# A change to a kernel

A Trainium2 kernel in Tile for eight cores. Each change is traced through the code before it is run; then its result is given, and at the end why.

## The inputs

From the reference program:

~~~python
D_MODEL = 1024
BATCH = 1
SEQ = 512
DEPTH = 1
HEAD_DIM = 64
MIX_WIDTH = D_MODEL
DIFF_VDIM = 2 * HEAD_DIM
DIFF_HEADS = (MIX_WIDTH // 2) // DIFF_VDIM
SB_HEADS = (MIX_WIDTH // 2) // HEAD_DIM
DIFF_QK = DIFF_HEADS * 2 * HEAD_DIM
DIFF_V = DIFF_HEADS * DIFF_VDIM
SB_W = SB_HEADS * HEAD_DIM
IN_COLS = 2 * DIFF_QK + DIFF_V + 3 * SB_W
Q_BLOCK = 128
N_GROUPS = 4
EXPERTS_PER_GROUP = 8
TOP_K_IN_GROUP = 2
D_EXPERT = 256
N_MOD = 6
EPS = 1e-6
kernel_name = "hymba_diff_stickbreak_hmoe_block"
_drawn_inputs = setup_float32
def setup_float32(seed: int = 0) -> dict:
    key = jax.random.key(0)
    ks = jax.random.split(key, 24)
    f32 = jnp.float32
    L, D, d = DEPTH, D_MODEL, HEAD_DIM
    G, E, F = N_GROUPS, EXPERTS_PER_GROUP, D_EXPERT
    nrm = lambda k, shape, s: jax.random.normal(k, shape, f32) * s
    return {
        "x": nrm(ks[0], (BATCH, SEQ, D), 1.0),
        "c": nrm(ks[1], (BATCH, D), 1.0),
        "w_ada": nrm(ks[2], (L, D, N_MOD * D), 0.5 * D ** -0.5),
        "b_ada": nrm(ks[3], (L, N_MOD * D), 0.02),
        "g_attn": 1.0 + nrm(ks[4], (L, D), 0.05),
        "w_in": nrm(ks[5], (L, D, IN_COLS), D ** -0.5),
        "q_norm_g": 1.0 + nrm(ks[6], (L, d), 0.05),
        "k_norm_g": 1.0 + nrm(ks[7], (L, d), 0.05),
        "lambda_q1": nrm(ks[8], (L, d), 0.1),
        "lambda_k1": nrm(ks[9], (L, d), 0.1),
        "lambda_q2": nrm(ks[10], (L, d), 0.1),
        "lambda_k2": nrm(ks[11], (L, d), 0.1),
        "diff_out_g": 1.0 + nrm(ks[12], (L, DIFF_VDIM), 0.05),
        "sb_out_g": 1.0 + nrm(ks[13], (L, d), 0.05),
        "w_out": nrm(ks[14], (L, MIX_WIDTH, D), MIX_WIDTH ** -0.5),
        "g_ffn": 1.0 + nrm(ks[15], (L, D), 0.05),
        "w_group": nrm(ks[16], (L, D, G), D ** -0.5),
        "b_group": nrm(ks[17], (L, G), 0.01),
        "w_erouter": nrm(ks[18], (L, G, D, E), D ** -0.5),
        "b_expert": nrm(ks[19], (L, G, E), 0.01),
        "w1": nrm(ks[20], (L, G, E, D, F), D ** -0.5),
        "w3": nrm(ks[21], (L, G, E, D, F), D ** -0.5),
        "w2": nrm(ks[22], (L, G, E, F, D), F ** -0.5),
    }
def setup_float32(seed=0):
    import zlib
    import numpy as np
    out = dict(_drawn_inputs(seed))
    spreads = {}
    factors = {'g_attn': 3.439,
     'q_norm_g': 6.832,
     'k_norm_g': 7.317,
     'lambda_q1': 4.368,
     'lambda_k1': 8.0,
     'lambda_q2': 8.0,
     'diff_out_g': 5.338,
     'sb_out_g': 4.548,
     'g_ffn': 3.164,
     'b_group': 8.0,
     'b_expert': 8.0}
    for name, (base, spread) in spreads.items():
        noise = np.random.default_rng([zlib.crc32(name.encode()), seed]).standard_normal(out[name].shape)
        drawn = base * np.exp(spread * noise) if base else spread * noise
        out[name] = __import__('jax').numpy.asarray(drawn.astype(out[name].dtype))
    for name, factor in factors.items():
        out[name] = (out[name] * factor).astype(out[name].dtype)
    return out
def setup_inputs():
    return {k: jnp.asarray(v).astype(jnp.bfloat16) for k, v in setup_float32(0).items()}
~~~

## The kernel

This version passes the check below.

~~~python
import numpy as np
import ml_dtypes
import concourse.bass as bass
from concourse import mybir
BF = mybir.dt.bfloat16
F32 = mybir.dt.float32
F32R = mybir.dt.float32r
AF = mybir.ActivationFunctionType
ALU = mybir.AluOpType
AX = mybir.AxisListType
GROUPS = [list(range(8))]
NEG = -1.0e30
EPS = 1e-6
CAP = 64
SYNC_DEP = mybir.DependencyInfo(mybir.DependencyClass.Sync, mybir.DependencyReason.DATA)
def input_shard_spec():
    e = (None, ("core_a", "core_b"), "hbm", None, None)
    return {"w1": e, "w3": e, "w2": e}
def _alibi():
    s = np.arange(512)
    t = np.zeros((8, 2, 512))
    for r in range(8):
        slope = 2.0 ** (-2.0 * (r // 2 + 1))
        t[r, 0] = slope * 128 * (s // 128)
        t[r, 1] = slope * (s % 128)
    return t.astype(ml_dtypes.bfloat16)
def kernel(tc, ins, outs):
    nc = tc.nc
    V, S, G, T, SP = nc.vector, nc.scalar, nc.gpsimd, nc.tensor, nc.sync
    pid = nc.partition_id()
    alibi_d = nc.inline_tensor(_alibi(), name="alibi_tab")
    with tc.sbuf_pool(name="sb", bufs=1) as P, tc.psum_pool(name="ps", bufs=7) as PP, tc.psum_pool(name="pw", bufs=1) as PW:
        pools = [P]
        def sb(name, shape, dt=F32):
            return pools[-1].tile(shape, dt, name=name)
        def keep(name, shape, dt=F32):
            return P.tile(shape, dt, name=name)
        def bank(name, dt=F32, n=512):
            return PP.tile([128, n], dt, name=name, tag="bank")
        warm_ps = PW.tile([128, 512], F32, name="warm_ps")
        def keep_warm(n):
            for _ in range(n):
                T.matmul(warm_ps[:], zerob[:, 0:128], warm_rhs[:], start=True, stop=True)
        def after(inst, earlier, why):
            tc.add_manual_dep(inst.ins, earlier.ins.name, SYNC_DEP, reason=why)
        def exchange(out_ap, in_ap, stream=None, **how):
            red = "reduce" in how
            with tc.collective(replica_groups=GROUPS, shared_ins=[in_ap] if red else [], shared_outs=[out_ap], sems=1, stream=stream) as cc:
                (recv,) = cc.sems
                inc = cc.remote_dma_broadcast_einops(out_ap, in_ap, remote_sem=recv, **how)
                cc.wait_inc(recv, inc, acquire=[out_ap], acquire_for_writing=[in_ap] if red else [])
        phase_a = tc.sbuf_pool(name="pa", bufs=1)
        pools.append(phase_a.__enter__())
        cin = keep("cin", [8, 128], BF)
        SP.dma_start(out=cin[:], in_=ins["c"].rearrange("o (k p) -> (o k) p", p=128))
        wada = ins["w_ada"][0]
        wada1 = sb("wada1", [128, 8, 256], BF)
        S.dma_start(out=wada1[:], in_=wada.rearrange("(k p) (j c) -> p k j c", p=128, c=256)[:, :, bass.ds(pid, 1), :].rearrange("p k o c -> p k (o c)"))
        rows = keep("rows", [96, 128], BF)
        V.memset(rows[:], 0.0)
        S.dma_start(out=rows[8:16, :], in_=ins["g_attn"].rearrange("o (k p) -> (o k) p", p=128))
        S.dma_start(out=rows[24:72, :], in_=ins["b_ada"].rearrange("o (k p) -> (o k) p", p=128))
        x = sb("x", [128, 4, 1024], BF)
        xsrc = ins["x"][0].rearrange("(b p) d -> p b d", p=128)
        SP.dma_start(out=x[:, 0:2, :], in_=xsrc[:, 0:2, :])
        SP.dma_start(out=x[:, 2:4, :], in_=xsrc[:, 2:4, :])
        SP.dma_start(out=rows[72:73, 0:64], in_=ins["q_norm_g"][:, :])
        SP.dma_start(out=rows[73:74, 0:64], in_=ins["k_norm_g"][:, :])
        W = sb("W", [128, 8, 448], BF)
        w64 = ins["w_in"][0].rearrange("(k p) (j c) -> p k j c", p=128, c=64)
        w128 = ins["w_in"][0].rearrange("(k p) (j c) -> p k j c", p=128, c=128)
        head = pid // 2
        def colchunk(view, idx):
            return view[:, :, bass.ds(idx, 1), :].rearrange("p k o c -> p k (o c)")
        wload = []
        for i, (c0, c1, view, idx) in enumerate((
            (0, 64, w64, pid + 8), (64, 128, w64, pid + 32), (128, 192, w64, pid), (192, 256, w64, pid + 24),
            (256, 384, w128, head + 8), (384, 448, w64, pid + 40),
        )):
            wload.append(SP.dma_start(out=W[:, :, c0:c1], in_=colchunk(view, idx)))
        onesf = keep("onesf", [128, 128])
        V.memset(onesf[:], 1.0)
        ones = keep("ones", [128, 128], BF)
        V.memset(ones[:], 1.0)
        ones_neg = keep("ones_neg", [128, 128], BF)
        V.memset(ones_neg[:], -1.0)
        zerob = keep("zerob", [128, 128], BF)
        V.memset(zerob[:], 0.0)
        warm_rhs = keep("warm_rhs", [128, 512], BF)
        V.memset(warm_rhs[:], 0.0)
        onesr = keep("onesr", [128, 2], F32R)
        V.tensor_copy(onesr[:], onesf[:, 0:2])
        mhalf = keep("mhalf", [128, 4])
        V.memset(mhalf[:], -0.5)
        epst = keep("epst", [128, 1])
        V.memset(epst[:], EPS)
        colscale = keep("colscale", [128, 1])
        V.memset(colscale[:], 1.0)
        V.memset(colscale[64:128, :], 0.125)
        rows2 = keep("rows2", [16, 128], BF)
        V.memset(rows2[:], 0.0)
        gvec = keep("gvec", [128, 1])
        V.memset(gvec[:], 1.0)
        dummy = keep("dummy", [1, 8])
        behind = []
        def made(name, src, fill, op, base, cm, step, dt=BF):
            t = keep(name, [128, 128], dt)
            inst = G.affine_select(out=t[:], in_=src[:], pattern=[[step, 128]], compare_op=op, fill=fill, base=base, channel_multiplier=cm)
            if behind:
                after(inst, behind[0], "GpSimd is free for the exchange")
            return t
        ident = made("ident", ones, 0.0, ALU.is_equal, 0, 1, -1)
        identf = made("identf", onesf, 0.0, ALU.is_equal, 0, 1, -1, F32)
        ordered = tc.manual_schedule(engines={mybir.EngineType.PE, mybir.EngineType.Activation, mybir.EngineType.DVE})
        ordered.__enter__()
        S.activation(dummy[:, 0:1], epst[0:1, :], AF.Silu)
        keep_warm(4)
        cT_ps = bank("cvec_ps", BF)
        T.transpose(cT_ps[:, 0:8], cin[:], ident[0:8, 0:8])
        sc_f = sb("sc_f", [128, 8])
        S.activation(sc_f[:], cT_ps[:, 0:8], AF.Silu)
        cs = sb("cs", [128, 8, 2], BF)
        V.tensor_copy(cs[:, :, 0], sc_f[:])
        V.tensor_tensor(cs[:, :, 1], sc_f[:], cs[:, :, 0], ALU.subtract)
        def ada(w, m_count, name):
            ps = bank(name + "_ps")
            for m in range(m_count):
                for k in range(8):
                    T.matmul(ps[:, 2 * m:2 * m + 2], w[:, k, m * 128:(m + 1) * 128], cs[:, k, :], start=(k == 0), stop=(k == 7))
            mine = sb(name + "_mine", [128, m_count])
            last = V.tensor_reduce(mine[:], ps[:, 0:2 * m_count].rearrange("p (m t) -> p m t", t=2), axis=AX.X, op=ALU.add)
            return mine, last
        keep_warm(4)
        m1, m1_inst = ada(wada1, 2, "ada1")
        keep_warm(2)
        mod1 = sb("mod1", [128, 8, 2])
        exchange(mod1[:], m1[:], repeat="R p f -> S p R f")
        for d in wload[2:]:
            after(d, m1_inst, "keep the queue short for the exchange")
        behind.append(m1_inst)
        mask_k = made("mask_k", zerob, NEG, ALU.is_gt, 0, -1, 1)
        tri_neg = made("tri_neg", ones_neg, 0.0, ALU.is_ge, 0, 1, -1)
        mask_q = made("mask_q", zerob, NEG, ALU.is_ge, 0, 1, -1)
        tri_lt = made("tri_lt", ones, 0.0, ALU.is_gt, 0, -1, 1)
        hsel = keep("hsel", [128, 2, 4, 16])
        behind_hsel = G.affine_select(out=hsel[:], in_=onesf[:].rearrange("p (a j q) -> p a j q", a=2, j=4), pattern=[[-16, 2], [-32, 4], [-1, 16]], compare_op=ALU.is_equal, fill=0.0, base=0, channel_multiplier=1)
        after(behind_hsel, m1_inst, "GpSimd is free for the exchange")
        psel = keep("psel", [128, 8, 16], BF)
        behind_psel = G.affine_select(out=psel[:], in_=ones[:].rearrange("p (r q) -> p r q", q=16), pattern=[[-16, 8], [-1, 16]], compare_op=ALU.is_equal, fill=0.0, base=0, channel_multiplier=1)
        after(behind_psel, m1_inst, "GpSimd is free for the exchange")
        psum16 = keep("psum16", [128, 16])
        V.tensor_reduce(psum16[:], psel[:].rearrange("p r q -> p q r"), axis=AX.X, op=ALU.add)
        rsum = keep("rsum", [128, 4, 64], BF)
        V.memset(rsum[:], 0.0)
        for b in range(4):
            G.tensor_copy(rsum[:, b, b * 16:(b + 1) * 16], psum16[:])
        iota1 = keep("iota1", [128, CAP], BF)
        G.iota(iota1[:], [[1, CAP]], base=1, channel_multiplier=0, allow_small_or_imprecise_dtypes=True)
        sel8f = keep("sel8f", [8, 8, 128], BF)
        behind_sel8f = G.affine_select(out=sel8f[:], in_=onesf[0:8, 0:1].unsqueeze(2).to_broadcast([8, 8, 128]), pattern=[[-1, 8], [0, 128]], compare_op=ALU.is_equal, fill=0.0, base=0, channel_multiplier=1)
        after(behind_sel8f, m1_inst, "GpSimd is free for the exchange")
        wada2 = sb("wada2", [128, 8, 512], BF)
        SP.dma_start(out=wada2[:], in_=wada.rearrange("(k p) (j c) -> p k j c", p=128, c=512)[:, :, bass.ds(pid + 4, 1), :].rearrange("p k o c -> p k (o c)"))
        late = []
        al = keep("al", [2, 512], BF)
        late.append(SP.dma_start(out=al[:], in_=alibi_d[bass.ds(pid, 1), :, :].rearrange("o a s -> (o a) s")))
        lamr = keep("lamr", [1, 4, 64], BF)
        for j, nm in enumerate(("lambda_q1", "lambda_k1", "lambda_q2", "lambda_k2")):
            late.append(SP.dma_start(out=lamr[:, j, :], in_=ins[nm][:, :]))
        xo = keep("xo", [64, 1024], BF)
        xq = ins["x"][0].rearrange("(b q p) d -> q b p d", q=8, p=16)
        for b in range(4):
            late.append(SP.dma_start(out=xo[b * 16:(b + 1) * 16, :], in_=xq[bass.ds(pid, 1), b, :, :].rearrange("o p d -> (o p) d")))
        late.append(SP.dma_start(out=rows2[0:8, :], in_=ins["g_ffn"].rearrange("o (k p) -> (o k) p", p=128)))
        late.append(SP.dma_start(out=rows2[8:9, :], in_=ins["diff_out_g"][:, :]))
        late.append(SP.dma_start(out=rows2[9:10, 0:64], in_=ins["sb_out_g"][:, :]))
        late.append(SP.dma_start(out=rows2[9:10, 64:128], in_=ins["sb_out_g"][:, :]))
        brow = keep("brow", [1, 36], BF)
        late.append(SP.dma_start(out=brow[:, 0:4], in_=ins["b_group"][:, :]))
        late.append(SP.dma_start(out=brow[:, 4:36], in_=ins["b_expert"].rearrange("o g e -> o (g e)")))
        Wr = keep("Wr", [128, 8, 36], BF)
        late.append(SP.dma_start(out=Wr[:, :, 0:4], in_=ins["w_group"][0].rearrange("(k p) e -> p k e", p=128)))
        for g in range(4):
            late.append(SP.dma_start(out=Wr[:, :, 4 + 8 * g:12 + 8 * g], in_=ins["w_erouter"][0, g].rearrange("(k p) e -> p k e", p=128)))
        for d in late:
            after(d, m1_inst, "keep the queue short for the exchange")
        wout = keep("wout", [128, 8, 1024], BF)
        w1s = [keep(f"w1_{e}", [128, 8, 256], BF) for e in range(4)]
        w3s = [keep(f"w3_{e}", [128, 8, 256], BF) for e in range(4)]
        w2s = [keep(f"w2_{e}", [128, 2, 1024], BF) for e in range(4)]
        xT = sb("xT", [128, 8, 512], BF)
        junk = wada1[:, 0:4, :].rearrange("p k c -> p (k c)")
        junk2 = wada1[:, 4:8, :].rearrange("p k c -> p (k c)")
        ssq = sb("ssq", [128, 4])
        for hf in range(2):
            for kq in range(2):
                tp = bank("xT_ps", BF, 1024)
                for k in range(4):
                    for b in range(2):
                        T.transpose(tp[:, k * 256 + b * 128:k * 256 + (b + 1) * 128], x[:, hf * 2 + b, (kq * 4 + k) * 128:(kq * 4 + k + 1) * 128], ident[:])
                dst = xT[:, kq * 4:kq * 4 + 4, hf * 256:(hf + 1) * 256]
                src = tp[:].rearrange("p (k t) -> p k t", t=256)
                if kq:
                    S.copy(dst, src)
                else:
                    V.tensor_copy(dst, src)
        rT_ps = bank("rT_ps", BF)
        T.transpose(rT_ps[:, 0:96], rows[:], ident[0:96, 0:96])
        rT = keep("rT", [128, 96])
        V.tensor_copy(rT[:], rT_ps[:, 0:96])
        def over_rows(r, n):
            return r.unsqueeze(2).to_broadcast([128, r.shape[1], n])
        m1f = sb("m1f", [128, 16])
        V.tensor_tensor(m1f[:], mod1[:].rearrange("p r f -> p (r f)"), rT[:, 24:40], ALU.add)
        sh_a = m1f[:, 0:8]
        Ga = sb("Ga", [128, 8])
        V.scalar_tensor_tensor(Ga[:], m1f[:, 8:16], 1.0, rT[:, 8:16], op0=ALU.add, op1=ALU.mult)
        Wh = sb("Wh", [128, 8, 256], BF)
        Wl = sb("Wl", [128, 8, 256], BF)
        Wv = sb("Wv", [128, 8, 2, 192], BF)
        def modulated(hi, lo, src, k):
            S.activation(hi, src, AF.Copy, scale=Ga[:, k:k + 1])
            return V.scalar_tensor_tensor(lo, src, Ga[:, k:k + 1], hi, op0=ALU.mult, op1=ALU.subtract)
        def modulated_qk(g):
            cols = slice(g * 128, (g + 1) * 128)
            for k in range(8):
                modulated(Wh[:, k, cols], Wl[:, k, cols], W[:, k, cols], k)
        modulated_qk(0)
        for b in range(4):
            if b % 2 == 0:
                S.activation(junk, x[:, b, :], AF.Square, accum_out=ssq[:, b:b + 1])
            else:
                V.scalar_tensor_tensor(junk2, x[:, b, :], 1.0, x[:, b, :], op0=ALU.mult, op1=ALU.mult, accum_out=ssq[:, b:b + 1])
        rsx = keep("rsx", [128, 4])
        V.tensor_scalar(rsx[:], ssq[:], 1.0 / 1024, EPS, op0=ALU.mult, op1=ALU.add)
        G.tensor_tensor(rsx[:], rsx[:], mhalf[:], ALU.pow)
        diag = sb("diag", [128, 4, 128])
        G.tensor_tensor(diag[:], identf[:].unsqueeze(1).to_broadcast([128, 4, 128]), over_rows(rsx[:], 128), ALU.mult)
        shs = sb("shs", [128, 8, 2], BF)
        G.tensor_copy(shs[:, :, 0], sh_a)
        G.tensor_tensor(shs[:, :, 1], sh_a, shs[:, :, 0], ALU.subtract)
        modulated_qk(1)
        S.activation(dummy[:, 1:2], Wh[0:1, 7, 255:256], AF.Softplus)
        rbc_ps = bank("rbc_ps")
        rbc = sb("rbc", [128, 512])
        big = []
        for hf in range(2):
            big.append(SP.dma_start(out=wout[:, :, hf * 512:(hf + 1) * 512], in_=ins["w_out"][0].rearrange("(k p) d -> p k d", p=128)[:, :, hf * 512:(hf + 1) * 512]))
        for e in range(4):
            big.append(SP.dma_start(out=w1s[e][:], in_=ins["w1"][0, 0, e].rearrange("(k p) f -> p k f", p=128)))
            big.append(SP.dma_start(out=w3s[e][:], in_=ins["w3"][0, 0, e].rearrange("(k p) f -> p k f", p=128)))
        for e in range(4):
            big.append(SP.dma_start(out=w2s[e][:], in_=ins["w2"][0, 0, e].rearrange("(k p) f -> p k f", p=128)))
        for d in big:
            after(d, m1_inst, "keep the queue short for the exchange")
        qk_ps = [bank("qk_ps0"), bank("qk_ps1")]
        V.scalar_tensor_tensor(gvec[0:64, :], rT[0:64, 72:73], 0.125, rT[0:64, 73:74], op0=ALU.mult, op1=ALU.mult)
        bqk = [sb(f"bqk{g}", [128, 1]) for g in range(2)]
        qf = sb("qf", [128, 512])
        kf = sb("kf", [64, 512])
        kz = sb("kz", [128, 512])
        G.memset(kz[0:64, :], 0.0)
        kn = sb("kn", [128, 512])
        G.memset(kn[64:128, :], 0.0)
        rqk = [sb(f"rqk{g}", [128, 4]) for g in range(2)]
        raw = [sb(f"qk_raw{g}", [128, 512]) for g in range(2)]
        sq = [sb(f"qk_sq{g}", [64, 512], F32R) for g in range(2)]
        def project(g, ks):
            for k in ks:
                T.matmul(qk_ps[g][:], Wh[:, k, g * 128:(g + 1) * 128], xT[:, k, :], start=(k == 0), stop=False)
                T.matmul(qk_ps[g][:], Wl[:, k, g * 128:(g + 1) * 128], xT[:, k, :], start=False, stop=(k == 7))
        def bias(g):
            ps = bank("bias_ps")
            for k in range(8):
                T.matmul(ps[:, 0:2], W[:, k, g * 128:(g + 1) * 128], shs[:, k, :], start=(k == 0), stop=(k == 7))
            V.tensor_reduce(bqk[g][:], ps[:, 0:2], axis=AX.X, op=ALU.add)
            if g:
                V.tensor_scalar(bqk[1][:], bqk[1][:], colscale[:], None, op0=ALU.mult)
        def evac_qk(g):
            if g:
                V.scalar_tensor_tensor(raw[1][:], qk_ps[1][:], colscale[:], rbc[:], op0=ALU.mult, op1=ALU.mult)
                V.tensor_scalar(qf[:], raw[1][:], bqk[1][:], None, op0=ALU.add)
            else:
                V.tensor_tensor(raw[0][:], qk_ps[0][:], rbc[:], ALU.mult)
                V.tensor_scalar(kf[:], raw[0][0:64, :], bqk[0][0:64, :], gvec[0:64, :], op0=ALU.add, op1=ALU.mult)
                V.tensor_scalar(kz[64:128, :], raw[0][64:128, :], bqk[0][64:128, :], None, op0=ALU.add)
            S.activation(sq[g][:], raw[g][0:64, :], AF.Square, bias=bqk[g][0:64, :])
        def stats(g):
            ps = bank("ss_ps")
            for b in range(4):
                T.matmul(ps[:, 2 * b:2 * b + 2], sq[g][:, b * 128:(b + 1) * 128], onesr[0:64, :], start=True, stop=True)
            V.tensor_scalar(rqk[g][:], ps[:, 0:8:2], 1.0 / 64, EPS, op0=ALU.mult, op1=ALU.add)
            G.tensor_tensor(rqk[g][:], rqk[g][:], mhalf[:], ALU.pow)
        def modulated_v(ks):
            for k in ks:
                S.activation(Wv[:, k, 0, :], W[:, k, 256:448], AF.Copy, scale=Ga[:, k:k + 1])
        project(0, range(8))
        project(1, range(3))
        for b in range(4):
            T.matmul(rbc_ps[:, b * 128:(b + 1) * 128], onesf[:], diag[:, b, :], start=True, stop=True)
        S.copy(rbc[:], rbc_ps[:])
        modulated_v(range(4))
        project(1, range(3, 5))
        bias(0)
        bias(1)
        lp = keep("lp", [1, 2, 64])
        V.tensor_tensor(lp[:], lamr[:, 0:4:2, :], lamr[:, 1:4:2, :], ALU.mult)
        lsum = keep("lsum", [1, 2])
        V.tensor_reduce(lsum[:], lp[:], axis=AX.X, op=ALU.add)
        evac_qk(0)
        project(1, range(5, 8))
        bv_ps = bank("bv_ps")
        for k in range(8):
            T.matmul(bv_ps[0:2, 0:192], shs[:, k, :], W[:, k, 256:448], start=(k == 0), stop=(k == 7))
        stats(0)
        modulated_v(range(4, 8))
        evac_qk(1)
        al_ps = bank("al_ps")
        T.matmul(al_ps[:], ones[0:2, :], al[:], start=True, stop=True)
        m2, m2_inst = ada(wada2, 4, "ada2")
        mod2 = keep("mod2", [128, 8, 4])
        exchange(mod2[:], m2[:], repeat="R p f -> S p R f")
        dg = sb("dg", [128, 4, 128])
        V.tensor_tensor(dg[:], identf[:].unsqueeze(1).to_broadcast([128, 4, 128]), over_rows(rqk[0][:], 128), ALU.mult)
        bv2 = sb("bv2", [2, 192])
        V.tensor_copy(bv2[:], bv_ps[0:2, 0:192])
        def low_v(ks):
            for k in ks:
                V.scalar_tensor_tensor(Wv[:, k, 1, :], W[:, k, 256:448], Ga[:, k:k + 1], Wv[:, k, 0, :], op0=ALU.mult, op1=ALU.subtract)
        zt = [bank("z_ps0"), bank("z_ps1"), bank("z_ps2")]
        zreg = [zt[0][:, 0:512], zt[1][:, 0:384], zt[2][:, 0:256], zt[2][:, 256:384]]
        def z_scores(kb):
            T.matmul(zreg[kb], kz[:, kb * 128:(kb + 1) * 128], qf[:, kb * 128:512], start=(kb < 3), stop=True, skip_group_check=(kb == 3))
            T.matmul(zreg[kb][:, 0:128], ident[:], mask_k[:], start=False, stop=True, skip_group_check=True)
        z_scores(0)
        rk_ps = bank("rk_ps")
        for b in range(4):
            T.matmul(rk_ps[0:64, b * 128:(b + 1) * 128], onesf[:, 0:64], dg[:, b, :], start=True, stop=True)
        low_v(range(2))
        V.tensor_tensor(kn[0:64, :], kf[:], rk_ps[0:64, :], ALU.mult)
        z_scores(1)
        stats(1)
        z_scores(2)
        z_scores(3)
        alr = sb("alr", [128, 4, 128])
        alm = sb("alm", [128, 4, 128])
        V.tensor_copy(alr[:].rearrange("p b k -> p (b k)"), al_ps[:])
        G.tensor_tensor(alm[:], alr[:], mask_q[:].unsqueeze(1).to_broadcast([128, 4, 128]), ALU.add)
        spf, sph, spl = [], [], []
        for kb in range(4):
            f = sb(f"spf{kb}", [128, 512 - kb * 128])
            S.activation(f[:], zreg[kb], AF.Softplus)
            spf.append(f)
        low_v(range(2, 8))
        def split_sp(kb):
            w = 512 - kb * 128
            hi = sb(f"sph{kb}", [128, w], BF)
            lo = sb(f"spl{kb}", [128, w], BF)
            S.copy(hi[:], spf[kb][:])
            G.tensor_tensor(lo[:], spf[kb][:], hi[:], ALU.subtract)
            sph.append(hi)
            spl.append(lo)
        S.activation(lsum[:], lsum[:], AF.Exp)
        nl = keep("nl", [1, 1])
        order = (3, 2, 1, 0)
        s_ps = {}
        for qb in order:
            w = (qb + 1) * 128
            s_ps[qb] = bank("s_ps")
            T.matmul(s_ps[qb][:, 0:w], qf[:, qb * 128:w], kn[:, 0:w], start=True, stop=True)
        prs, rls = {}, {}
        def softmax(qb):
            w = (qb + 1) * 128
            ps = s_ps[qb]
            s_ = sb(f"s{qb}", [128, w])
            rq = rqk[1][:, qb:qb + 1]
            if qb:
                V.scalar_tensor_tensor(s_[:, 0:qb * 128], ps[:, 0:qb * 128], rq, alr[:, 0:qb, :].rearrange("p b k -> p (b k)"), op0=ALU.mult, op1=ALU.add)
            V.scalar_tensor_tensor(s_[:, qb * 128:w], ps[:, qb * 128:w], rq, alm[:, qb, :], op0=ALU.mult, op1=ALU.add)
            nm = sb(f"nm{qb}", [128, 1])
            V.tensor_reduce(nm[:], s_[:], axis=AX.X, op=ALU.max, negate=True)
            pr = sb(f"pr{qb}", [128, w])
            l = sb(f"l{qb}", [128, 1])
            S.activation(pr[:], s_[:], AF.Exp, bias=nm[:], accum_out=l[:])
            prs[qb], rls[qb] = pr, l
        softmax(3)
        split_sp(0)
        softmax(2)
        split_sp(1)
        vv = sb("vv", [128, 4, 192])
        bvb = sb("bvb", [128, 192])
        bvb_ps = bank("bvb_ps")
        T.matmul(bvb_ps[:, 0:192], onesf[0:2, :], bv2[:], start=True, stop=True)
        V.tensor_copy(bvb[:], bvb_ps[:, 0:192])
        def values(b):
            ps = bank("v_ps")
            for k in range(8):
                T.matmul(ps[:, 0:384], xT[:, k, b * 128:(b + 1) * 128], Wv[:, k, :, :].rearrange("p t f -> p (t f)"), start=(k == 0), stop=(k == 7))
            V.scalar_tensor_tensor(vv[:, b, :], ps[:, 0:192], rsx[:, b:b + 1], bvb[:], op0=ALU.mult, op1=ALU.add)
            V.scalar_tensor_tensor(vv[:, b, :], ps[:, 192:384], rsx[:, b:b + 1], vv[:, b, :], op0=ALU.mult, op1=ALU.add)
        values(0)
        softmax(1)
        split_sp(2)
        softmax(0)
        split_sp(3)
        for b in (1, 2, 3):
            values(b)
        V.tensor_tensor(nl[:], lsum[:, 1:2], lsum[:, 0:1], ALU.subtract)
        V.tensor_scalar(nl[:], nl[:], -0.2, None, op0=ALU.add)
        def tri(kb):
            w = 512 - kb * 128
            for k2 in range(kb, 4):
                o = (k2 - kb) * 128
                lhs = tri_neg if k2 == kb else ones_neg
                T.matmul(zreg[kb][:, o:w], lhs[:], sph[k2][:, 0:w - o], start=False, stop=True, skip_group_check=True)
                T.matmul(zreg[kb][:, o:w], lhs[:], spl[k2][:, 0:w - o], start=False, stop=True, skip_group_check=True)
        ctx = sb("ctx", [128, 4, 192])
        aT, pTs = [None] * 4, [None] * 4
        def prob_t(qb):
            w = (qb + 1) * 128
            tps = bank("pt_ps")
            for kb in range(qb + 1):
                T.transpose(tps[:, kb * 128:(kb + 1) * 128], prs[qb][:, kb * 128:(kb + 1) * 128], identf[:])
            pT = sb(f"pT{qb}", [128, w])
            V.tensor_copy(pT[:], tps[:, 0:w])
            pTs[qb] = pT
            V.reciprocal(rls[qb][:], rls[qb][:])
        def diff_out(qb):
            po = bank("po_ps")
            for kb in range(qb + 1):
                T.matmul(po[:, 0:128], pTs[qb][:, kb * 128:(kb + 1) * 128], vv[:, kb, 0:128], start=(kb == 0), stop=(kb == qb))
            V.tensor_scalar(ctx[:, qb, 0:128], po[:, 0:128], rls[qb][:], None, op0=ALU.mult)
        def weights(kb):
            a = sb(f"aT{kb}", [128, 512 - kb * 128])
            S.activation(a[:], zreg[kb], AF.Exp)
            aT[kb] = a
        prob_t(3)
        tri(0)
        weights(0)
        prob_t(2)
        tri(1)
        weights(1)
        prob_t(1)
        prob_t(0)
        tri(2)
        tri(3)
        weights(2)
        weights(3)
        r2_ps = bank("r2_ps", BF)
        T.transpose(r2_ps[:, 0:16], rows2[:], ident[0:16, 0:16])
        rT2 = keep("rT2", [128, 16])
        V.tensor_copy(rT2[:], r2_ps[:, 0:16])
        gd8 = keep("gd8", [128, 1])
        V.tensor_scalar(gd8[:], rT2[:, 8:9], 0.8, None, op0=ALU.mult)
        nlb_ps = bank("nlb_ps")
        T.matmul(nlb_ps[:, 0:1], onesf[0:1, :], nl[:], start=True, stop=True)
        nlb = keep("nlb", [128, 1])
        V.tensor_copy(nlb[:], nlb_ps[:, 0:1])
        comb = keep("comb", [128, 64])
        V.scalar_tensor_tensor(comb[:], hsel[:, 1, :, :].rearrange("p j q -> p (j q)"), nlb[:], hsel[:, 0, :, :].rearrange("p j q -> p (j q)"), op0=ALU.mult, op1=ALU.add)
        m2f = keep("m2f", [128, 32])
        V.tensor_tensor(m2f[:], mod2[:].rearrange("p r f -> p (r f)"), rT[:, 40:72], ALU.add)
        gt_a, sh_f, gt_f = m2f[:, 0:8], m2f[:, 8:16], m2f[:, 24:32]
        Gf = keep("Gf", [128, 8])
        V.scalar_tensor_tensor(Gf[:], m2f[:, 16:24], 1.0, rT2[:, 0:8], op0=ALU.add, op1=ALU.mult)
        Wrf = keep("Wrf", [128, 8, 36])
        G.tensor_copy(Wrf[:], Wr[:])
        Wrg = keep("Wrg", [128, 8, 36])
        G.tensor_tensor(Wrg[:], Wrf[:], Gf[:].unsqueeze(2).to_broadcast([128, 8, 36]), ALU.mult)
        browf = keep("browf", [1, 36])
        G.tensor_copy(browf[:], brow[:])
        for qb in order:
            diff_out(qb)
        S.activation(dummy[:, 3:4], aT[3][0:1, 0:1], AF.Sqrt)
        pob = bank("pob_ps")
        for qb in range(4):
            for kb in range(qb + 1):
                o = (qb - kb) * 128
                T.matmul(pob[:, qb * 64:(qb + 1) * 64], aT[kb][:, o:o + 128], vv[:, kb, 128:192], start=(kb == 0), stop=(kb == qb))
        V.tensor_copy(ctx[:, :, 128:192], pob[:, 0:256].rearrange("p (b f) -> p b f", f=64))
        cat = keep("cat", [128, 4, 192])
        exchange(cat[:], ctx[:], rearrange="R (S p) b f -> S (R p) b f", sizes=dict(p=16))
        lc_ps = bank("lc_ps")
        for k in range(8):
            T.matmul(lc_ps[0:1, 0:36], sh_f[:, k:k + 1], Wrf[:, k, :], start=(k == 0), stop=(k == 7))
        V.tensor_tensor(browf[:], browf[:], lc_ps[0:1, 0:36], ALU.add)
        lcb_ps = bank("lcb_ps")
        T.matmul(lcb_ps[0:64, 0:36], onesf[0:1, 0:64], browf[:], start=True, stop=True)
        lcb = keep("lcb", [64, 36])
        V.tensor_copy(lcb[:], lcb_ps[0:64, 0:36])
        xoT = keep("xoT", [128, 8, 64])
        tp = bank("xoT_ps", BF)
        for k in range(8):
            T.transpose(tp[:, k * 64:(k + 1) * 64], xo[:, k * 128:(k + 1) * 128], ident[0:64, 0:64])
        V.tensor_copy(xoT[:].rearrange("p k t -> p (k t)"), tp[:])
        gf_ps = bank("gf_ps")
        T.transpose(gf_ps[0:8, 0:128], gt_f, identf[:])
        gfr = keep("gfr", [8, 128], BF)
        V.tensor_copy(gfr[:], gf_ps[0:8, 0:128])
        pools.pop()
        phase_a.__exit__(None, None, None)
        phase_b = tc.sbuf_pool(name="pb", bufs=1, reuse_waits="tile")
        pools.append(phase_b.__enter__())
        dT_ps = bank("dT_ps")
        for b in range(4):
            T.matmul(dT_ps[:, b * 64:(b + 1) * 64], cat[:, b, 0:128], comb[:], start=True, stop=True)
        keep_warm(1)
        nst = sb("nst", [128, 4])
        nsd = sb("nsd", [128, 4])
        for b in range(4):
            bj = sb(f"bj{b}", [128, 64])
            V.scalar_tensor_tensor(bj[:], cat[:, b, 128:192], 1.0, cat[:, b, 128:192], op0=ALU.mult, op1=ALU.mult, accum_out=nst[:, b:b + 1])
        dsq = sb("dsq", [128, 256], F32R)
        S.activation(dsq[:], dT_ps[:, 0:256], AF.Square)
        S.activation(nst[:], nst[:], AF.Sqrt, scale=1.0 / 64, bias=epst[:])
        V.reciprocal(nst[:], nst[:])
        st2_ps = bank("st2_ps")
        for c_ in range(2):
            T.matmul(st2_ps[:, 2 * c_:2 * c_ + 2], dsq[:, c_ * 128:(c_ + 1) * 128], onesr[:], start=True, stop=True)
        keep_warm(2)
        S.activation(nsd[:], st2_ps[:, 0:4], AF.Sqrt, scale=1.0 / 128, bias=epst[:])
        srs = sb("srs", [128, 4, 128])
        hs2 = hsel[:].rearrange("p a j q -> p (a j q)")
        for b in (0, 1):
            S.activation(srs[:, b, :], hs2, AF.Copy, scale=nst[:, b:b + 1])
        for b in (2, 3):
            G.tensor_scalar(srs[:, b, :], hs2, nst[:, b:b + 1], None, op0=ALU.mult)
        V.reciprocal(nsd[:], nsd[:])
        ddg = sb("ddg", [128, 2, 128])
        for c_ in range(2):
            V.tensor_scalar(ddg[:, c_, :], identf[:], nsd[:, 2 * c_:2 * c_ + 1], None, op0=ALU.mult)
        dTs = sb("dTs", [128, 256])
        V.tensor_scalar(dTs[:], dT_ps[:, 0:256], gd8[:], None, op0=ALU.mult)
        sT2_ps = bank("sT2_ps")
        def sb_transpose(b):
            for a_ in range(2):
                T.matmul(sT2_ps[a_ * 64:(a_ + 1) * 64, b * 64:(b + 1) * 64], cat[:, b, 128:192], srs[:, b, a_ * 64:(a_ + 1) * 64], start=True, stop=True)
        db_ps = bank("db_ps")
        for b in range(2):
            sb_transpose(b)
        for c_ in range(2):
            T.matmul(db_ps[:, c_ * 128:(c_ + 1) * 128], onesf[:], ddg[:, c_, :], start=True, stop=True)
        for b in range(2, 4):
            sb_transpose(b)
        ch = sb("ch", [128, 2, 256], BF)
        cl = sb("cl", [128, 2, 256], BF)
        def chunk(t, j):
            return t[:, j // 4, :].rearrange("f (b i p) -> f b i p", b=4, i=4)[:, :, j % 4, :]
        dn = sb("dn", [128, 256])
        V.tensor_tensor(dn[:], dTs[:], db_ps[:, 0:256], ALU.mult)
        S.activation(ch[:, 0, :], dn[:], AF.Copy)
        S.activation(ch[:, 1, :], sT2_ps[:, 0:256], AF.Copy, scale=rT2[:, 9:10])
        V.tensor_tensor(cl[:, 0, :], dn[:], ch[:, 0, :], ALU.subtract)
        V.scalar_tensor_tensor(cl[:, 1, :], sT2_ps[:, 0:256], rT2[:, 9:10], ch[:, 1, :], op0=ALU.mult, op1=ALU.subtract)
        x1 = sb("x1", [128, 8, 64])
        x1b = sb("x1b", [128, 8, 64], BF)
        x1q = sb("x1q", [128, 8, 64], F32R)
        lg_ps = bank("lg_ps")
        sx_ps = bank("sx_ps")
        for dc in range(8):
            ps = bank("wo_ps")
            for i, j in enumerate(range(8)):
                T.matmul(ps[:, 0:64], wout[:, j, dc * 128:(dc + 1) * 128], chunk(ch, j), start=(i == 0), stop=False)
                T.matmul(ps[:, 0:64], wout[:, j, dc * 128:(dc + 1) * 128], chunk(cl, j), start=False, stop=(i == 7))
            V.scalar_tensor_tensor(x1[:, dc, :], ps[:, 0:64], gt_a[:, dc:dc + 1], xoT[:, dc, :], op0=ALU.mult, op1=ALU.add)
            S.activation(x1q[:, dc, :], x1[:, dc, :], AF.Square)
            G.tensor_copy(x1b[:, dc, :], x1[:, dc, :])
        for dc in range(8):
            T.matmul(lg_ps[0:64, 0:36], x1[:, dc, :], Wrg[:, dc, :], start=(dc == 0), stop=(dc == 7))
        for dc in range(8):
            T.matmul(sx_ps[0:64, 0:2], x1q[:, dc, :], onesr[:], start=(dc == 0), stop=(dc == 7))
        rs1 = sb("rs1", [64, 1])
        S.activation(rs1[:], sx_ps[0:64, 0:1], AF.Sqrt, scale=1.0 / 1024, bias=epst[0:64, :])
        V.reciprocal(rs1[:], rs1[:])
        lg = sb("lg", [64, 36])
        V.scalar_tensor_tensor(lg[:], lg_ps[0:64, 0:36], rs1[:], lcb[:], op0=ALU.mult, op1=ALU.add)
        LG = sb("LG", [128, 4, 36])
        exchange(LG[:], lg[:], stream="logits", repeat="R (b p) f -> S (R p) b f", sizes=dict(b=4, p=16))
        gft = keep("gft", [128, 1024], BF)
        gft_ps = [bank("gft_ps") for _ in range(2)]
        def gate(hf):
            for j in range(4):
                T.matmul(gft_ps[hf][:, j * 128:(j + 1) * 128], sel8f[:, hf * 4 + j, :], gfr[:], start=True, stop=True)
        tps = []
        for hf in range(2):
            tp = bank("x1t_ps", BF)
            for j in range(4):
                T.transpose(tp[0:64, j * 128:(j + 1) * 128], x1b[:, hf * 4 + j, :], ident[:])
            tps.append(tp)
        gate(0)
        gate(1)
        pay = sb("pay", [64, 2, 512], BF)
        H = [sb(f"H{hf}", [128, 4, 512], BF) for hf in range(2)]
        S.activation(pay[:, 0, :], tps[0][0:64, :], AF.Copy, scale=rs1[:])
        exchange(H[0][:], pay[:, 0, :], stream="h0", repeat="R (b p) f -> S (R p) b f", sizes=dict(b=4, p=16))
        V.tensor_scalar(pay[:, 1, :], tps[1][0:64, :], rs1[:], None, op0=ALU.mult)
        exchange(H[1][:], pay[:, 1, :], stream="h1", repeat="R (b p) f -> S (R p) b f", sizes=dict(b=4, p=16))
        S.activation(dummy[:, 4:5], rs1[0:1, :], AF.Exp)
        gl = LG[:, :, 0:4]
        gm = sb("gm", [128, 4])
        V.tensor_reduce(gm[:], gl, axis=AX.X, op=ALU.max)
        gd = sb("gd", [128, 4, 4])
        V.tensor_tensor(gd[:], gl, over_rows(gm[:], 4), ALU.subtract)
        ge = sb("ge", [128, 4, 4])
        S.activation(ge[:], gd[:], AF.Exp)
        for hf in range(2):
            S.copy(gft[:, hf * 512:(hf + 1) * 512], gft_ps[hf][:])
        gdm = sb("gdm", [128, 4, 4])
        V.tensor_scalar(gdm[:], gd[:], -NEG, None, op0=ALU.mult)
        em = sb("em", [128, 4, 32])
        V.tensor_tensor(em[:].rearrange("p b (g e) -> p b g e", e=8), LG[:, :, 4:36].rearrange("p b (g e) -> p b g e", e=8), gdm[:].unsqueeze(3).to_broadcast([128, 4, 4, 8]), ALU.add)
        own = sb("own", [128, 4, 4])
        V.tensor_copy(own[:], em[:, :, bass.ds(pid * 4, 4)])
        t8 = sb("t8", [128, 4, 8])
        for b in range(4):
            V.max(t8[:, b, :], em[:, b, :])
        e2 = sb("e2", [128, 4])
        V.tensor_tensor(e2[:], t8[:, :, 1], t8[:, :, 0], ALU.subtract)
        S.activation(e2[:], e2[:], AF.Exp)
        S.activation(dummy[:, 5:6], e2[0:1, 0:1], AF.Silu)
        mk = sb("mk", [128, 4, 4], BF)
        V.tensor_tensor(mk[:], own[:], t8[:, :, 1:2].to_broadcast([128, 4, 4]), ALU.is_ge)
        op_ps = [bank("op_ps"), warm_ps]
        def residual(hf):
            for j in range(4):
                T.matmul(op_ps[hf][0:64, j * 128:(j + 1) * 128], x1[:, hf * 4 + j, :], identf[:], start=(j == 0), stop=True, skip_group_check=(j > 0))
        residual(0)
        keep_warm(3)
        pos_ps = bank("pos_ps")
        for b in range(4):
            for b2 in range(b):
                T.matmul(pos_ps[:, b * 4:b * 4 + 4], ones[:], mk[:, b2, :], start=(b2 == 0), stop=False)
            T.matmul(pos_ps[:, b * 4:b * 4 + 4], tri_lt[:], mk[:, b, :], start=(b == 0), stop=True)
        residual(1)
        post = sb("post", [128, 4, 4], BF)
        V.scalar_tensor_tensor(post[:].rearrange("p b e -> p (b e)"), pos_ps[:, 0:16], 1.0, mk[:].rearrange("p b e -> p (b e)"), op0=ALU.add, op1=ALU.mult)
        Sel = sb("Sel", [128, 4, 4, CAP], BF)
        for hf in range(2):
            V.tensor_tensor(Sel[:, 2 * hf:2 * hf + 2, :, :].rearrange("p b e c -> p (b e) c"), iota1[:].unsqueeze(1).to_broadcast([128, 8, CAP]), post[:, 2 * hf:2 * hf + 2, :].rearrange("p b e -> p (b e)").unsqueeze(2).to_broadcast([128, 8, CAP]), ALU.is_equal)
        hs = sb("hs", [128, 8, 4 * CAP], BF)
        f1_ps = [bank("f1_ps0"), bank("f1_ps1")]
        def gather_part(ps, dc, bs):
            for b in bs:
                T.matmul(ps[:, 0:256], H[dc // 4][:, b, (dc % 4) * 128:(dc % 4 + 1) * 128], Sel[:, b, :, :].rearrange("p e c -> p (e c)"), start=(b == 0), stop=(b == 3))
        def gather_out(ps, dc):
            if dc:
                S.activation(hs[:, dc, :], ps[:, 0:256], AF.Identity, scale=Gf[:, dc:dc + 1], bias=sh_f[:, dc:dc + 1])
            else:
                V.tensor_scalar(hs[:, dc, :], ps[:, 0:256], Gf[:, dc:dc + 1], sh_f[:, dc:dc + 1], op0=ALU.mult, op1=ALU.add)
        def ffn1(k):
            for e in range(4):
                for i, wt in enumerate((w1s[e], w3s[e])):
                    for f in range(2):
                        o = (e * 2 + f) * 64
                        first = k == 0 and e == 0 and f == 0
                        T.matmul(f1_ps[i][:, o:o + 64], wt[:, k, f * 128:(f + 1) * 128], hs[:, k, e * CAP:(e + 1) * CAP], start=first, stop=(k == 7), skip_group_check=True)
        def gather(dc):
            ps = bank("hs_ps")
            gather_part(ps, dc, range(4))
            gather_out(ps, dc)
        first = [bank("hs_ps") for _ in range(3)]
        for bs in ((0, 1), (2, 3)):
            for dc in range(3):
                gather_part(first[dc], dc, bs)
        for dc in range(3):
            gather_out(first[dc], dc)
        postf = sb("postf", [128, 4, 4])
        V.scalar_tensor_tensor(postf[:].rearrange("p b e -> p (b e)"), pos_ps[:, 0:16], 1.0, mk[:].rearrange("p b e -> p (b e)"), op0=ALU.add, op1=ALU.mult)
        gsum = sb("gsum", [128, 4])
        V.tensor_reduce(gsum[:], ge[:], axis=AX.X, op=ALU.add)
        wa = sb("wa", [128, 4])
        V.scalar_tensor_tensor(wa[:], e2[:], 1.0, gsum[:], op0=ALU.add, op1=ALU.mult)
        V.reciprocal(wa[:], wa[:])
        wb = sb("wb", [128, 4])
        V.tensor_tensor(wb[:], wa[:], e2[:], ALU.mult)
        V.tensor_tensor(wa[:], wa[:], wb[:], ALU.subtract)
        cw = sb("cw", [128, 4, 4])
        V.tensor_tensor(cw[:], own[:], t8[:, :, 0:1].to_broadcast([128, 4, 4]), ALU.is_equal)
        V.tensor_tensor(cw[:], cw[:], over_rows(wa[:], 4), ALU.mult)
        V.tensor_tensor(cw[:], cw[:], over_rows(wb[:], 4), ALU.add)
        SelW = sb("SelW", [128, 4, 4, CAP], BF)
        for b in range(4):
            G.tensor_tensor(SelW[:, b, :, :], Sel[:, b, :, :], cw[:, b, :].unsqueeze(2).to_broadcast([128, 4, CAP]), ALU.mult)
        GATED = {2: (0, 1), 3: (2,), 4: (3,), 5: (4, 5), 6: (6,), 7: (7,)}
        for dc in range(2, 8):
            if dc > 2:
                gather(dc)
            ffn1(dc - 2)
            for u in GATED.get(dc, ()):
                c = slice(u // 4 * 512, u // 4 * 512 + 512)
                V.tensor_tensor(w2s[u % 4][:, :, c], w2s[u % 4][:, :, c], gft[:, c].unsqueeze(1).to_broadcast([128, 2, 512]), ALU.mult)
        sT = sb("sT", [128, 2, 512], BF)
        sT_ps = bank("sT_ps", BF, 1024)
        for pr_ in range(2):
            for b in range(4):
                T.transpose(sT_ps[:, pr_ * 512 + b * 128:pr_ * 512 + (b + 1) * 128], SelW[:, b, 2 * pr_:2 * pr_ + 2, :].rearrange("p e c -> p (e c)"), ident[:])
        V.tensor_copy(sT[:].rearrange("p a t -> p (a t)"), sT_ps[:])
        ffn1(6)
        ffn1(7)
        cnt_ps = bank("cnt_ps")
        for b in range(4):
            T.matmul(cnt_ps[0:1, 0:4], ones[:, 0:1], mk[:, b, :], start=(b == 0), stop=(b == 3))
        cnt = sb("cnt", [1, 1], mybir.dt.int32)
        V.tensor_reduce(cnt[:], cnt_ps[0:1, 0:4], axis=AX.X, op=ALU.max)
        hg = sb("hg", [128, 4, 2 * CAP], BF)
        sl = sb("sl", [128, 512])
        for pr_ in range(2):
            c = slice(pr_ * 256, (pr_ + 1) * 256)
            S.activation(sl[:, c], f1_ps[0][:, c], AF.Silu)
            V.tensor_tensor(hg[:, 2 * pr_:2 * pr_ + 2, :].rearrange("p e c -> p (e c)"), sl[:, c], f1_ps[1][:, c], ALU.mult)
        ye = sb("ye", [128, 2, 1024], BF)
        yp = [sb(f"yp{hf}", [128, 4, 512], BF) for hf in range(2)]
        yr = [sb(f"yr{hf}", [128, 4, 512], BF) for hf in range(2)]
        ot = [sb(f"ot{hf}", [64, 512], BF) for hf in range(2)]
        of = [sb(f"of{hf}", [128, 4, 512], BF) for hf in range(2)]
        def ffn2(hf):
            c0, c1 = hf * 512, (hf + 1) * 512
            for pr_ in range(2):
                ps = bank("f2_ps")
                for e2_ in range(2):
                    e = pr_ * 2 + e2_
                    for f in range(2):
                        T.matmul(ps[e2_ * 64:(e2_ + 1) * 64, :], hg[:, e, f * CAP:(f + 1) * CAP], w2s[e][:, f, c0:c1], start=(f == 0), stop=(f == 1))
                if pr_:
                    S.copy(ye[:, pr_, c0:c1], ps[:])
                else:
                    V.tensor_copy(ye[:, pr_, c0:c1], ps[:])
        def scatter(hf):
            c0, c1 = hf * 512, (hf + 1) * 512
            for b in range(4):
                ps = bank("sc_ps")
                for pr_ in range(2):
                    T.matmul(ps[:], sT[:, pr_, b * 128:(b + 1) * 128], ye[:, pr_, c0:c1], start=(pr_ == 0), stop=(pr_ == 1))
                if b == 1:
                    V.tensor_copy(yp[hf][:, b, :], ps[:])
                else:
                    S.copy(yp[hf][:, b, :], ps[:])
        def output(hf):
            for b in range(4):
                T.matmul(op_ps[hf][0:64, :], rsum[:, b, :], yr[hf][:, b, :], start=False, stop=True, skip_group_check=True)
            if hf:
                S.copy(ot[hf][:], op_ps[hf][0:64, :])
            else:
                V.tensor_copy(ot[hf][:], op_ps[hf][0:64, :])
            exchange(of[hf][:], ot[hf][:], stream=f"o{hf}", repeat="R (b p) f -> S (R p) b f", sizes=dict(b=4, p=16))
            SP.dma_start(out=outs[0][0].rearrange("(b p) d -> p b d", p=128)[:, :, hf * 512:(hf + 1) * 512], in_=of[hf][:])
        def further_passes(hf):
            c0, c1 = hf * 512, (hf + 1) * 512
            with tc.If(count > CAP):
                pa, pt, pf = bank("px"), bank("pxt", BF), [bank("pf0"), bank("pf1")]
                V.tensor_copy(left[:], postf[:])
                for h_ in range(2):
                    V.tensor_copy(H_x[:, :, h_ * 512:(h_ + 1) * 512], H[h_][:])
                with tc.For_i(CAP, count, CAP):
                    V.tensor_scalar(left[:], left[:], float(-CAP), None, op0=ALU.add)
                    V.tensor_tensor(Sel_x[:].rearrange("p b e c -> p (b e) c"), iota1[:].unsqueeze(1).to_broadcast([128, 16, CAP]), left[:].rearrange("p b e -> p (b e)").unsqueeze(2).to_broadcast([128, 16, CAP]), ALU.is_equal)
                    for i in range(2):
                        T.matmul(pf[i][:], zerob[:, 0:128], warm_rhs[:], start=True, stop=False, skip_group_check=True)
                    with tc.For_i(0, 8, 1) as k:
                        for b in range(4):
                            T.matmul(pa[:, 0:256], H_x[:, b, bass.ds(k * 128, 128)], Sel_x[:, b, :, :].rearrange("p e c -> p (e c)"), start=(b == 0), stop=(b == 3))
                        V.tensor_scalar(hs_x[:], pa[:, 0:256], Gf[:, bass.ds(k, 1)], sh_f[:, bass.ds(k, 1)], op0=ALU.mult, op1=ALU.add)
                        for e in range(4):
                            for i, wt in enumerate((w1s[e], w3s[e])):
                                for f in range(2):
                                    o = (e * 2 + f) * 64
                                    T.matmul(pf[i][:, o:o + 64], wt[:, bass.ds(k, 1), f * 128:(f + 1) * 128].rearrange("p o f -> p (o f)"), hs_x[:, e * CAP:(e + 1) * CAP], start=False, stop=True, skip_group_check=True)
                    S.activation(sl_x[:], pf[0][:], AF.Silu)
                    V.tensor_tensor(hg_x[:], sl_x[:], pf[1][:], ALU.mult)
                    for b in range(4):
                        V.tensor_tensor(Sel_x[:, b, :, :], Sel_x[:, b, :, :], cw[:, b, :].unsqueeze(2).to_broadcast([128, 4, CAP]), ALU.mult)
                    for pr_ in range(2):
                        for b in range(4):
                            T.transpose(pt[:, b * 128:(b + 1) * 128], Sel_x[:, b, 2 * pr_:2 * pr_ + 2, :].rearrange("p e c -> p (e c)"), ident[:])
                        V.tensor_copy(sT_x[:, pr_, :], pt[:])
                        for e2_ in range(2):
                            e = pr_ * 2 + e2_
                            for f in range(2):
                                o = (e * 2 + f) * 64
                                T.matmul(pa[e2_ * 64:(e2_ + 1) * 64, :], hg_x[:, o:o + 64], w2s[e][:, f, c0:c1], start=(f == 0), stop=(f == 1))
                        V.tensor_copy(ye_x[:, pr_, :], pa[:])
                    for b in range(4):
                        for pr_ in range(2):
                            T.matmul(pa[:], sT_x[:, pr_, b * 128:(b + 1) * 128], ye_x[:, pr_, :], start=(pr_ == 0), stop=(pr_ == 1))
                        V.tensor_tensor(yp[hf][:, b, :], yp[hf][:, b, :], pa[:], ALU.add)
        left = sb("left", [128, 4, 4])
        Sel_x = sb("Sel_x", [128, 4, 4, CAP], BF)
        H_x = sb("H_x", [128, 4, 1024], BF)
        hs_x = sb("hs_x", [128, 4 * CAP], BF)
        hg_x = sb("hg_x", [128, 8 * CAP], BF)
        sl_x = sb("sl_x", [128, 8 * CAP])
        sT_x = sb("sT_x", [128, 2, 512], BF)
        ye_x = sb("ye_x", [128, 2, 512], BF)
        ffn2(0)
        ffn2(1)
        scatter(0)
        count = nc.values_load(cnt[:], min_val=0, max_val=512)
        further_passes(0)
        exchange(yr[0][:], yp[0][:], stream="y0", rearrange="R (S p) b f -> S (R p) b f", sizes=dict(p=16))
        scatter(1)
        further_passes(1)
        exchange(yr[1][:], yp[1][:], stream="y1", rearrange="R (S p) b f -> S (R p) b f", sizes=dict(p=16))
        output(0)
        output(1)
        ordered.__exit__(None, None, None)
        phase_b.__exit__(None, None, None)
~~~

## The check

Each version is built for the chip and then run in the instruction-level simulator with its race detector on. The run must end, and the outputs must be finite and agree with the reference within bounds. A version can fail by a data race, a semaphore race, a deadlock, NaN or inf, wrong values, a read of memory that it has not written, or a refusal by the build. The simulator fills memory that was never written with NaN and refuses most reads of bytes that still belong to an earlier tile. Tile gives a tile its slot at its first write; tiles of one tag take their slots in the order in which the code first writes them, while other ready work may be reordered; a deadlock over slots is found when the kernel is built.

## Change 1, to the kernel above

~~~diff
--- before.py
+++ after.py
@@ -1,5 +1,7 @@
 import numpy as np
 import ml_dtypes
+from concourse.libnrt import get_dma_mask_from_physical
+from concourse.replica_groups import PhysicalAddress, logical_to_physical_core_id
 import concourse.bass as bass
 from concourse import mybir
 BF = mybir.dt.bfloat16
@@ -682,6 +684,9 @@
         for b in range(4):
             G.tensor_tensor(SelW[:, b, :, :], Sel[:, b, :, :], cw[:, b, :].unsqueeze(2).to_broadcast([128, 4, CAP]), ALU.mult)
         GATED = {2: (0, 1), 3: (2,), 4: (3,), 5: (4, 5), 6: (6,), 7: (7,)}
+        of = [sb(f"of{hf}", [128, 4, 512], BF) for hf in range(2)]
+        for hf in range(2):
+            G.memset(of[hf][:], 0.0)
         for dc in range(2, 8):
             if dc > 2:
                 gather(dc)
@@ -712,7 +717,6 @@
         yp = [sb(f"yp{hf}", [128, 4, 512], BF) for hf in range(2)]
         yr = [sb(f"yr{hf}", [128, 4, 512], BF) for hf in range(2)]
         ot = [sb(f"ot{hf}", [64, 512], BF) for hf in range(2)]
-        of = [sb(f"of{hf}", [128, 4, 512], BF) for hf in range(2)]
         def ffn2(hf):
             c0, c1 = hf * 512, (hf + 1) * 512
             for pr_ in range(2):
@@ -735,6 +739,19 @@
                     V.tensor_copy(yp[hf][:, b, :], ps[:])
                 else:
                     S.copy(yp[hf][:, b, :], ps[:])
+        def to_first(landing, rows_, stream):
+            with tc.collective(replica_groups=GROUPS, shared_outs=[landing[:]], sems=1, stream=stream) as cc:
+                (recv,) = cc.sems
+                for arm in tc.SwitchCoreId([mybir.EngineType.Pool]):
+                    rank = arm.logical % 8
+                    phys = [logical_to_physical_core_id(arm.logical - rank + r, arm.node_id_4) for r in range(8)]
+                    masks = [get_dma_mask_from_physical(p, phys[0]) for p in phys]
+                    first = PhysicalAddress.from_phys(phys[0], node_id=arm.node_id_4)
+                    assert phys[rank] == arm.pa.phys
+                    for b in range(4):
+                        cc.remote_dma(landing[rank * 16:(rank + 1) * 16, b, :], rows_[b * 16:(b + 1) * 16, :], remote_sem=recv, pid=first.pnc, routing_id=first.rid, dma_engine_mask=masks[rank])
+                    if rank == 0:
+                        cc.wait_inc(recv, 4 * sum(bin(m).count("1") for m in masks), acquire=[landing[:]])
         def output(hf):
             for b in range(4):
                 T.matmul(op_ps[hf][0:64, :], rsum[:, b, :], yr[hf][:, b, :], start=False, stop=True, skip_group_check=True)
@@ -742,7 +759,7 @@
                 S.copy(ot[hf][:], op_ps[hf][0:64, :])
             else:
                 V.tensor_copy(ot[hf][:], op_ps[hf][0:64, :])
-            exchange(of[hf][:], ot[hf][:], stream=f"o{hf}", repeat="R (b p) f -> S (R p) b f", sizes=dict(b=4, p=16))
+            to_first(of[hf], ot[hf], f"o{hf}")
             SP.dma_start(out=outs[0][0].rearrange("(b p) d -> p b d", p=128)[:, :, hf * 512:(hf + 1) * 512], in_=of[hf][:])
         def further_passes(hf):
             c0, c1 = hf * 512, (hf + 1) * 512
~~~

### Trace

1. The hunks in order.
   - Two imports: mask and physical-address helpers.
   - `of` (two tiles, [128, 4, 512] bf16, 4096 bytes per partition each) moves ahead of the `ffn1` loop, and each gets `G.memset(of[hf][:], 0.0)`.
   - The old `of` line goes.
   - `to_first` is added: a collective with one semaphore, a per-core switch on Pool, four `remote_dma` per rank, and a wait in rank 0's arm.
   - `output` calls `to_first(of[hf], ot[hf], f"o{hf}")` where `exchange` stood.

2. Space. Two tiles of 4096 bytes exist before and after under the names `of0` and `of1`, in the same pool with `bufs=1`. The pool total does not grow. No PSUM tag changes, so the order of the `bank` tiles stays.

3. Is the memset legal? GpSimd writes SBUF, bf16, 2048 elements on 128 partitions. The Trainium skill's page on the GPSIMD engine lists `memset` among its operations, and its ban concerns PSUM only. The bytes may lie where `pa` tiles lay, but `phase_b` has `reuse_waits="tile"`, so Tile holds the first write for the earlier tiles.

4. Neighbours on Pool. Before the memsets stand the `SelW` products; later come the sends. Pool is not in `manual_schedule`, so the memsets may be issued earlier or later. They read no tile and feed only the collective and the final `SP.dma_start`. They add time, not a cycle.

5. Does the layout still match? `xo[b * 16:(b + 1) * 16, :]` holds tokens b*128 + rank*16 + p, and `x1`, `rsum` and `ot` keep those 64 rows. The send writes `landing[rank * 16:(rank + 1) * 16, b, :]` from `rows_[b * 16:(b + 1) * 16, :]`.
   - Rank 0, b=0: rows 0..15 to partitions 0..15, tokens 0..15.
   - Rank 3, b=1: rows 16..31 to partitions 48..63, tokens 176..191.
   - Rank 7, b=3: rows 48..63 to partitions 112..127, tokens 496..511.
   The output view `(b p) d -> p b d` puts partition p, block b at token b*128 + p. All three agree. The 32 sends per half cover 128 × 4 rows once each, so no two remote writes overlap.

6. Are operands in bounds? Source and destination are both [16, 512] bf16, stepping partitions in dim 0 only. 7*16+16 = 128 and 3*16+16 = 64 are the exact ends.

7. Semaphore count. Each rank issues four sends with `dma_engine_mask=masks[rank]`, and rank 0 waits for `4 * sum(bin(m).count("1") for m in masks)`. If each send adds one per engine of its mask, rank r adds 4·popcount(masks[r]), and the sum over eight ranks is exactly the wait. The skill's DMA page says only a full count means all data has landed; here all 32 sends are counted and the wait is for their total, so no part of it can stand in for a missing send. The body of `remote_dma` is left out, so its increment cannot be confirmed.

8. Could a wait of one half be met by the other? `to_first` opens a fresh `tc.collective` with `sems=1` and stream `o0` or `o1`. Each half has its own semaphore object, and on ranks 1 to 7 nobody increments or waits on `recv`. No shared count shows in these lines.

9. Does a peer's write race rank 0's memset? `shared_outs=[landing[:]]` declares the landing buffer to the collective, the same declaration that `exchange` uses for `shared_outs=[out_ap]`. The memset is a prior write to that tile, so Tile's dependency puts it before this core's part in the collective. How readiness is sent to peers is left out.

10. Does rank 0's output DMA read too early? `cc.wait_inc(..., acquire=[landing[:]])` sits in rank 0's arm, after its own sends. `SP.dma_start(... in_=of[hf][:])` reads the acquired tile, so Tile orders it behind the switch. On core 0 the result is complete.

11. Can the Pool wait lock the group? Rank 0 waits in `o0` for the `ot[0]` of all ranks. Each `ot[0]` needs `yr[0]`, hence exchange `y0`, which stands before `output(0)`. No sender in `o0` waits for rank 0's arrivals, because only rank 0 has the wait. `o1` needs `y1`, again earlier in code. If Pool took `o0` ahead of some `y1` work, `o0` would still complete from `y0` alone. No cycle follows.

12. The removed block: `exchange` had a `wait_inc` on every core and delivered every rank's 64 rows to every core. On ranks 1 to 7 that wait and that data both go. Who writes `of` there? Every send carries `pid=first.pnc, routing_id=first.rid`, with `first` built from `phys[0]`, so all 32 sends of a half land on rank 0. The only writer on ranks 1 to 7 is `G.memset(of[hf][:], 0.0)`.

13. What then leaves ranks 1 to 7? The line `SP.dma_start(out=outs[0][0]...[:, :, hf * 512:(hf + 1) * 512], in_=of[hf][:])` is outside the switch and runs on all eight cores. Ranks 1 to 7 write 512 × 1024 zeros into their `outs[0]`. The memory was written, so there is no NaN and no unwritten read; the values are finite and wrong. The version before gave each core the full block.

14. Is that seen? No line declares an output held by the first core only: `input_shard_spec` covers only `w1`, `w3` and `w2`. If only core 0's copy is compared, step 10 makes the value right; which copies are compared is left out.

15. Weighing. Layout, count, space and ordering close on the printed lines, apart from the unseen body of `remote_dma`. The one certain effect is zeros on seven cores, on every schedule. A check that holds each core's output to the reference would see finite wrong values; a check of core 0 alone would pass. The forecast is wrong values, with real doubt because the comparison across cores is not printed.

Verdict before the run: it gives wrong values (chance of passing: 42 in 100).

### Result

The version passed the check.

## Why change 1 passed

A near version read memory that it had not written, or went out of bounds:

~~~text
concourse.bass_interp.WorkerFailure: Worker process crashed during simulation: 2 (exit code 1), 3 (exit code 1), 5 (exit code 1), 6 (exit code 1), 8 (exit code 1)
Worker 2 raised RuntimeError: Attempt to read data for sbuf tensor of0_1419 (id: 195) accessed memory that's potentially conflicting with
- kn_398 (line 37, id: 75)
- rqk0_400 (line 37, id: 76)
- rqk1_401 (line 37, id: 77)
- 
~~~

From that version to this one:

~~~diff
--- before.py
+++ after.py
@@ -685,4 +685,7 @@
             G.tensor_tensor(SelW[:, b, :, :], Sel[:, b, :, :], cw[:, b, :].unsqueeze(2).to_broadcast([128, 4, CAP]), ALU.mult)
         GATED = {2: (0, 1), 3: (2,), 4: (3,), 5: (4, 5), 6: (6,), 7: (7,)}
+        of = [sb(f"of{hf}", [128, 4, 512], BF) for hf in range(2)]
+        for hf in range(2):
+            G.memset(of[hf][:], 0.0)
         for dc in range(2, 8):
             if dc > 2:
@@ -715,5 +718,4 @@
         yr = [sb(f"yr{hf}", [128, 4, 512], BF) for hf in range(2)]
         ot = [sb(f"ot{hf}", [64, 512], BF) for hf in range(2)]
-        of = [sb(f"of{hf}", [128, 4, 512], BF) for hf in range(2)]
         def ffn2(hf):
             c0, c1 = hf * 512, (hf + 1) * 512
~~~

The easiest place to break was the landing buffer on the seven cores that receive nothing. Every send carries `pid=first.pnc, routing_id=first.rid`, so on ranks 1 to 7 no push ever fills `of`. Yet the `SP.dma_start(... in_=of[hf][:])` after the switch runs on all cores.

`G.memset(of[hf][:], 0.0)` keeps it right: it is the local write that makes those bytes `of`'s own before the DMA reads them. The rule comes from the check's text and the message: most reads of bytes still belonging to an earlier tile are refused. The near version differs only by lacking that memset and creating `of` later. Its Worker 2 stopped on a read of `of0`, "potentially conflicting with" `kn`, `rqk0` and `rqk1`, tiles of the closed `pa` pool.

On rank 0 the DMA is held for data by `cc.wait_inc(..., acquire=[landing[:]])`. That line only declares a count; a dependent after the join waits for the largest total over the arms, so the later DMA is covered. The rows sent tile the landing buffer exactly.

The other cores write zeros, and the version passed, so their copies evidently did not decide the comparison.

On a chip. No chip run of this version is shown, and a pass in the simulator leaves that open.

The trace in hindsight. Step 15 went wrong. Step 14 rightly left open which copies are compared, since no printed line says it; step 15 then chose "wrong values". The code pointed the other way: the function is named `to_first`, `phys[0]` is the only target, and zeros are written on purpose elsewhere, which suggests that only the first core's output counts. The comparison itself is not printed, so certainty was not available.

Step 12 found the decisive line, the memset as sole writer on ranks 1 to 7, and step 13 rightly drew "no unwritten read" from it; neither named it as what carries the pass.

Step 11 treats `wait_inc` as a wait executed on Pool, and step 10 orders the DMA behind the switch. The line executes nothing by default and holds this core's later accesses of `landing`, until the count arrives; step 10's result stands, through the join, and step 11's finding of no cycle stands too. Step 8's "nobody increments or waits" on ranks 1 to 7 is wrong: the join pads those arms to rank 0's total, and the DMA after it waits for that total there too. Step 11's "only rank 0 has the wait" and step 12's claim that the wait goes on ranks 1 to 7 share the fault. Step 3's claim about `reuse_waits="tile"` goes further than the printed code shows.

To carry over. When an all-to-all exchange becomes a send to one core, check on every other core who writes the landing buffer before any read of it that still runs there, since a tile that nothing has written may still lie on an earlier tile's bytes.
